# A change to a kernel

A Trainium2 kernel in raw Bass. Each change is traced through the code before it is run; then its result is given, and at the end why.

## The inputs

From the reference program:

~~~python
D_MODEL = 1024
BATCH = 1
SEQ = 512
DEPTH = 2
CONF_WIDTH = 512
CONF_KERNEL = 31
SC_WIDTH = 512
SC_KERNEL = 3
MLA_HEADS = 8
QK_NOPE = 64
QK_ROPE = 32
V_HEAD = 64
Q_LORA = 384
KV_LORA = 256
MLA_WIDTH = MLA_HEADS * V_HEAD
ROPE_THETA = 10000.0
Q_BLOCK = 128
N_BRANCH = 3
LN_EPS = 1e-5
RMS_EPS = 1e-6
DEEPNORM_ALPHA = (2 * DEPTH) ** 0.25
DEEPNORM_BETA = (8 * DEPTH) ** -0.25
ADA_SCALE = 0.5
IN_SIZES = (2 * CONF_WIDTH, CONF_WIDTH, 3 * SC_WIDTH, SC_WIDTH, Q_LORA, KV_LORA, QK_ROPE, MLA_WIDTH, N_BRANCH * D_MODEL)
D_IN = 2 * CONF_WIDTH + CONF_WIDTH + 3 * SC_WIDTH + SC_WIDTH + Q_LORA + KV_LORA + QK_ROPE + MLA_WIDTH + N_BRANCH * D_MODEL
CTX_LEN = 256
GRID_W = 64
N_MIXERS = 2
EXPAND = 2
D_INNER = EXPAND * D_MODEL
MLSTM_HEADS = 4
MLSTM_HEAD_DIM = D_INNER // MLSTM_HEADS
CHUNK = 64
CONV_K = 3
FOURIER_GROUPS = 8
FOURIER_GROUP_DIM = D_INNER // FOURIER_GROUPS
N_MLSTM_LAYERS = (DEPTH + 1) // 2
N_FOURIER_LAYERS = DEPTH // 2
EPS = 1e-6
H = MLSTM_HEADS
def setup_inputs(seed=0):
    out = dict(first_inputs(seed))
    for name, value in second_inputs(seed + 1).items():
        if name != "x":
            out[name + "_2"] = value
    return out
def setup_inputs(seed=0):
    import zlib
    import numpy as np
    out = dict(_drawn_inputs(seed))
    spreads = {}
    factors = {'b_ada': 8.0,
     'conv_a_w': 2.808,
     'conv_a_b': 8.0,
     'ln_a_g': 8.0,
     'ln_a_b': 8.0,
     'q_norm_g': 8.0,
     'kv_norm_g': 8.0,
     'w_uq': 8.0,
     'w_ukv': 4.372,
     'w_c_out': 4.558,
     'm_conv_b_2': 3.446,
     'm_b_i_2': 8.0}
    for name, (base, spread) in spreads.items():
        noise = np.random.default_rng([zlib.crc32(name.encode()), seed]).standard_normal(out[name].shape)
        drawn = base * np.exp(spread * noise) if base else spread * noise
        out[name] = __import__('jax').numpy.asarray(drawn.astype(out[name].dtype))
    for name, factor in factors.items():
        out[name] = (out[name] * factor).astype(out[name].dtype)
    return out
~~~

## The kernel

This version passes the check below. Parts that the changes do not touch are left out, as marked.

~~~python
from contextlib import ExitStack
import numpy as np
import concourse.bass as bass
from concourse import mybir
F32 = mybir.dt.float32
F32R = mybir.dt.float32r
I32 = mybir.dt.int32
ACT = mybir.ActivationFunctionType
ALU = mybir.AluOpType
AX = mybir.AxisListType.X
D = 1024
KT = D // 128
S = 512
# ... lines 14 to 17 left out
HEADS, NOPE, ROPE, VH = 8, 64, 32, 64
# ... lines 19 to 23 left out
CTX = 256
# ... lines 25 to 33 left out
HP = S // 2 + 2
EPS = 1e-6
BLK = 1024
# ... lines 37 to 61 left out
NVEC = _at
class Count:
    def __init__(self, known):
        self.n, self.at, self.known = 0, {}, known
# ... lines 66 to 71 left out
    def also(self, *label):
        assert label not in self.at, label
        self.at[label] = self.n
    def when(self, *label):
        return self.known[label] if self.known is not None else 1
def program(nc, io, known):
    ctx = ExitStack()
    with ctx:
        base = (nc.sbuf_base + 63) // 64 * 64
        names = [0]
        def at(offset, shape, dtype=F32):
            names[0] += 1
            return nc.alloc_sbuf_tensor_at(f"t{names[0]}_{offset}", list(shape), dtype, offset=base + offset)
        def sem(name):
            return ctx.enter_context(nc.semaphore(name))
        KB = 1024
        R_H, R_U, R_W = 0, 16 * KB, 48 * KB
        R_ADA, R_L, R_B = 84 * KB, 92 * KB, 122 * KB
        R_T, R_Q, R_V, R_C = 138 * KB, 148 * KB, 180 * KB, 196 * KB
        T = 2 * KB
# ... lines 92 to 96 left out
        ada_raw = [at(R_ADA + 4 * KB * i, [128, BLK]) for i in range(2)]
        q_lat, kv_lat = at(R_L, [128, 3, S]), at(R_L + 3 * T, [128, 2, S])
        qnH, qnL = at(R_L + 5 * T, [128, 3, S], F32R), at(R_L + 8 * T, [128, 3, S], F32R)
        knH, knL = at(R_L + 11 * T, [128, 2, S], F32R), at(R_L + 13 * T, [128, 2, S], F32R)
        PA = TAPS_A - 1
        a_pad, a_acc = at(R_L, [128, NA, PA + S]), at(R_L + 5 * T, [128, NA, S])
        aH, aL = at(R_L + 9 * T, [128, NA, S], F32R), at(R_L, [128, NA, S], F32R)
        sig = [at(R_L + (5 + i) * T, [128, S]) for i in range(4)] + [at(R_L + (13 + i) * T, [128, S]) for i in range(2)]
        bH, bL = at(R_B, [128, NA, S], F32R), at(R_B + 8 * KB, [128, NA, S], F32R)
        x_old = at(R_B, [128, KT, S])
        tmp = [at(R_T + T * i, [128, S]) for i in range(5)]
        b_pad = at(R_T + 3 * T, [128, TAPS_B - 1 + S])
        o_rows = at(R_L + 13 * T, [128, HEADS * VH])
# ... lines 110 to 116 left out
        ident, mask, ones = (at(R_C + T + 512 * i, [128, 128]) for i in range(3))
        vec = at(R_C + 2 * T, [128, NVEC])
        o_small = R_C + 2 * T + 4 * NVEC
        o_small += -o_small % 64
        c_in = at(o_small, [128, KT, 4])
        c_act = at(o_small + 128, [128, KT, 4])
        c_t = at(o_small + 256, [128, KT, 4])
        ada = at(o_small + 384, [128, 5, 3 * KT])
        o_small += 384 + 480 + 32
        eps_ln, eps_rms = at(o_small, [128, 1]), at(o_small + 32, [128, 1])
# ... lines 127 to 133 stand in the diff
        weights_hi, weights_lo = sem("weights_hi"), sem("weights_lo")
        raw_landed = [sem(f"raw_landed{i}") for i in range(RING)]
        ada_landed = [sem(f"ada_landed{i}") for i in range(2)]
        consts_landed, pos_landed, x_landed = sem("consts_landed"), sem("pos_landed"), sem("x_landed")
# ... lines 138 to 184 left out
        assert F0 + 24 * KB + 1056 <= R_C + T
# ... lines 186 to 197 left out
        AB = {key: BASE_A + i for i, key in enumerate(A_ORDER)}
# ... lines 199 to 204 left out
        cp, ca, cd = (Count(known and known[i]) for i in range(3))
        p, a, d = cp.mark, ca.mark, cd.mark
        P, A, Dn = cp.when, ca.when, cd.when
        def V(name, l=0, j=0, n=1):
            return vec[:, VEC[name, l] + j:VEC[name, l] + j + n]
# ... lines 210 to 218 left out
        def B_CG(l): return PER_LAYER * l + 39
        def B_Y(l): return PER_LAYER * l + 43
        def B_O(l): return PER_LAYER * l + 79
# ... lines 222 to 227 stand in the diff
            sp.dma_start(c_in[:], io["c_cols"]).then_inc(consts_landed, 16)
            sp.dma_start(vec[:], io["vectors"]).then_inc(consts_landed, 16)
            sp.dma_start(ident[:], io["ident"]).then_inc(consts_landed, 16)
            sp.dma_start(mask[:], io["causal"]).then_inc(consts_landed, 16)
            for r in range(RING):
                sp.dma_start(w_raw[r][:], io["blocks"][r]).then_inc(raw_landed[r], 16)
            with sp.Fori(1, NBLOCKS // RING) as i:
                for r in range(RING):
                    sp.wait_ge(weights_lo, i * RING + (r + 1 - RING))
                    sp.dma_start(w_raw[r][:], io["blocks"][i * RING + r]).then_inc(raw_landed[r], 16)
        @block.gpsimd
        def _(pool):
# ... lines 240 to 245 left out
        def _(act):
# ... lines 247 to 253 left out
                    act.activation(w_hi[b % RING][:], w_raw[b % RING][:], ACT.Copy).then_inc(weights_hi, 1)
                    split[0] += 1
            ada_sent = [0]
            def send_ada(n):
# ... lines 258 to 264 stand in the diff
                act.dma_start(x[:, j, :], io["x"][j]).then_inc(x_landed, 16)
            act.dma_start(tmp[0][:].bitcast(I32), io["positions"].partition_broadcast(128)).then_inc(pos_landed, 16)
            send_ada(2)
            act.wait_ge(consts_landed, 64)
            act.activation(c_t[:], c_in[:], ACT.Tanh, scale=0.5).then_inc(act_done, a("c_tanh"))
# ... lines 270 to 278 stand in the diff
                    if l:
                        act.wait_ge(pe_done, P("block", B_Y(l - 1) + 35))
                    act.activation(uH[:, j, :], tmp[j % 4][:], ACT.Copy).then_inc(act_done, a(l, "uH", j))
                if l:
# ... lines 283 to 285 left out
                def evac(dst, bank, label, step, func=ACT.Copy, **kw):
                    act.wait_ge(pe_done, P(*label))
                    act.activation(dst, bank, func, **kw).then_inc(act_done, a(*label))
                    if step is not None:
                        split_to(step + 1 + RING)
# ... lines 291 to 294 left out
                def square(dst, src, label, j, free):
                    if free is not None:
                        act.wait_ge(pe_done, P(*free))
                    act.activation(dst, src, ACT.Square).then_inc(act_done, a(*label, j))
# ... lines 299 to 344 left out
                def units(step, middle):
                    n = units_of(step)
# ... lines 347 to 351 left out
                        if n:
                            probs_unit()
                    ada_step(l, step)
                def ada_step(l, step):
# ... lines 356 to 364 stand in the diff
                        if j >= 2:
                            act.wait_ge(dve_done, Dn(l, "a", j - 2))
                        act.activation(tmp[j % 2][:], banks[0][:], ACT.Tanh, scale=0.5).then_inc(act_done, a(l, "a2", j))
                        split_to(B_A(l) + 2 * j + 1 + RING)
# ... lines 369 to 373 left out
                for j in range(NA):
                    for k, name in enumerate(("xb", "gc", "gb", "bg")):
# ... lines 376 to 449 left out
                for j in range(KT):
# ... lines 451 to 458 left out
                    if j == 0:
# ... lines 460 to 462 left out
                        for i in range(KT):
                            src = io["x"][i] if l == 0 else x_park[i]
                            act.dma_start(x_old[:, i, :], src).then_inc(x_back, 16)
# ... lines 466 to 496 left out
            def xm_evac(h, c):
# ... lines 498 to 502 left out
                if n >= 2:
                    act.wait_ge(xm_parked[c % 2], 16 * (n // 2))
                    act.wait_ge(dve_done, Dn("pads", *divmod(n - 2, NC)))
                    act.wait_ge(dve_done, Dn("xmL", *divmod(n - 2, NC)))
# ... lines 507 to 511 left out
                if n:
                    act.wait_ge(pe_done, P("gate_x", *divmod(n - 1, NC)))
                    act.wait_ge(dve_done, Dn("xmL", *divmod(n - 1, NC)))
# ... lines 515 to 531 left out
            for h in range(MH):
                if h + 1 < MH:
                    xm_evac(h + 1, 0)
                for e in range(NC):
                    act.wait_ge(pe_done, P("q", h, e))
                    act.activation(qH[:, e, :], banks[e % 2][:], ACT.Copy).then_inc(act_done, a("qH", h, e))
                    if h or e:
                        act.wait_ge(pe_done, P("gate_q", *divmod(NC * h + e - 1, NC)))
                        act.wait_ge(dve_done, Dn("qcL", *divmod(NC * h + e - 1, NC)))
# ... lines 541 to 575 left out
            act.activation(g_e[0:8, :], g_e[0:8, :], ACT.Ln, bias=ones[0:8, 0:1]).then_inc(act_done, a("g_ln"))
# ... lines 577 to 592 left out
            for h in range(MH):
# ... lines 594 to 618 left out
                for i in range(4):
                    weights_dir(i)
                    act.wait_ge(pe_done, P("o", h, i))
                    act.wait_ge(dve_done, Dn("ya", *divmod(NC * h + i - 1, NC)) if h or i else Dn("m_cols"))
# ... lines 623 to 628 left out
                    if h or i:
                        act.wait_ge(pe_done, P("pv", *divmod(4 * h + i - 1, 4)))
# ... lines 631 to 667 left out
            def fz_evac(g):
# ... lines 669 to 671 left out
                act.activation(f_b[:], banks[5][:, 0:HP], ACT.Copy, scale=V("not_first")).then_inc(act_done, a("f_b", g))
# ... lines 673 to 698 left out
        def _(dve):
            def wd(*label):
                dve.wait_ge(dve_done, Dn(*label) if label else cd.n)
            def wa(*label):
                dve.wait_ge(act_done, A(*label))
            def wp(*label):
                dve.wait_ge(pe_done, P(*label))
            def low(dst, src, hi, *label):
                dve.tensor_tensor(dst, src, hi.bitcast(F32), ALU.subtract).then_inc(dve_done, d(*label))
            def sigmoid_of(t):
                dve.tensor_scalar(t, t, 0.5, 0.5, ALU.mult, ALU.add).then_inc(dve_done, d())
                wd()
            dve.memset(ones[:], 1.0).then_inc(dve_done, d())
# ... lines 712 to 716 left out
            r_freq, r_phase, r_quarter, r_sign = (V("rope", 0, i)[64:128, :] for i in range(4))
# ... lines 718 to 721 left out
            dve.tensor_scalar(turn, ang, 1.0 / (2.0 * np.pi), r_phase, ALU.mult, ALU.add).then_inc(dve_done, d())
            magic = 12582912.0
            for c in (magic, -magic):
                wd()
                dve.tensor_scalar(turn, turn, c, None, ALU.add).then_inc(dve_done, d())
            for c in TWO_PI_PARTS:
                wd()
                dve.scalar_tensor_tensor(ang, turn, -c, ang, ALU.mult, ALU.add).then_inc(dve_done, d())
            wd()
            dve.tensor_scalar(ang, ang, r_quarter, None, ALU.add).then_inc(dve_done, d())
            wd()
            dve.tensor_scalar(ang, ang, 3.1415925, -3.1415925, ALU.min, ALU.max).then_inc(dve_done, d("rope_angle"))
            wa("c_tanh")
            dve.tensor_scalar(c_t[:], c_t[:], 0.5, 0.5, ALU.mult, ALU.add).then_inc(dve_done, d())
            wd()
# ... lines 737 to 750 stand in the diff
                    dve.wait_ge(x_landed, 16 * KT)
                wd()
                dve.tensor_scalar(scale1[:, 0, :], ada[:, l, KT:2 * KT], 1.0, None, ALU.add).then_inc(dve_done, d())
                wd()
                for j in range(KT):
                    if j >= 4:
                        wd(l, "uL", j - 4)
                    dve.tensor_scalar(tmp[j % 4][:], x[:, j, :], scale1[:, 0, j:j + 1], ada[:, l, j:j + 1],
                                      ALU.mult, ALU.add).then_inc(dve_done, d(l, "u", j))
# ... lines 760 to 768 left out
                for j in range(3):
                    dve.scalar_tensor_tensor(q_lat[:, j, :], q_lat[:, j, :], V("q_norm_g", l, j), tmp[2][:],
# ... lines 771 to 774 left out
                for j in range(2):
                    dve.scalar_tensor_tensor(kv_lat[:, j, :], kv_lat[:, j, :], V("kv_norm_g", l, j), tmp[3][:],
# ... lines 777 to 783 left out
                def rotate(dst, bank, *label):
# ... lines 785 to 788 left out
                    dve.tensor_tensor(dst, tmp[3][64:96, :], tmp[4][64:96, :], ALU.add).then_inc(dve_done, d(*label))
                wp(l, "k_rope")
                rotate(tmp[2][64:96, :], banks[1], l, "k_rope")
                if l:
                    wp(l - 1, "wo", KT - 1)
# ... lines 794 to 796 left out
                for h in range(HEADS):
                    wp(l, "q", h)
                    rotate(qf[64:96, h, :], banks[h % 2], l, "q_pe", h)
                wp(l, "v", 3)
# ... lines 801 to 804 left out
                def max_unit():
# ... lines 806 to 808 left out
                    wp(l, "s", u)
                    dve.tensor_tensor(s[:, i * 128:(i + 1) * 128], s[:, i * 128:(i + 1) * 128], mask[:], ALU.add).then_inc(dve_done, d())
# ... lines 811 to 815 left out
                def o_unit(u):
                    i, h = UNITS[u]
                    wp(l, "pv", u)
# ... lines 819 to 821 left out
                    if i and h == 0:
                        wp(l, "o_t", i - 1)
# ... lines 824 to 826 left out
                def o_turn(i):
                    wp(l, "o_t", i)
# ... lines 829 to 832 left out
                def conv_a(n):
                    while n and conv[0] < conv_ready[0] * TAPS_A:
                        j, k = conv[0] // TAPS_A, conv[0] % TAPS_A
                        src = a_pad[:, j, k:k + S]
                        if k == 0:
                            wd()
                            dve.tensor_scalar(a_acc[:, j, :], src, V("conv_a_w", l, j * TAPS_A), V("conv_a_b", l, j),
                                              ALU.mult, ALU.add).then_inc(dve_done, d(l, "tap", j, 0))
                        else:
                            wd(l, "tap", j, k - 1)
                            dve.scalar_tensor_tensor(a_acc[:, j, :], src, V("conv_a_w", l, j * TAPS_A + k), a_acc[:, j, :],
                                                     ALU.mult, ALU.add).then_inc(dve_done, d(l, "tap", j, k))
                        conv[0] += 1
                        n -= 1
                def units(step, middle):
                    n = units_of(step)
                    for k in range(max(n, 1)):
# ... lines 850 to 853 left out
                        if n and unit[0]:
                            o_unit(unit[0] - 1)
                            if unit[0] % HEADS == 0:
                                o_turn(unit[0] // HEADS - 1)
# ... lines 858 to 863 stand in the diff
                    units(2 * j, lambda: None)
                    def mid(j=j):
                        wa(l, "a2", j)
                        sigmoid_of(tmp[j % 2][:])
                        wp(l, "a1", j)
# ... lines 869 to 872 left out
                for j in range(NA):
                    units(8 + 4 * j, lambda: None)
                    def mid(j=j):
                        wa(l, "xb", j)
                        wp(l, "gc", j)
# ... lines 878 to 882 left out
                        if j == 0:
                            wp(l, "v", 3)
                        else:
                            wa(l, "bH", j - 1)
                        w = lambda k: V("conv_b_w", l, TAPS_B * j + k)
                        dve.tensor_scalar(tmp[2][:], b_pad[:, 0:S], w(0), None, ALU.mult).then_inc(dve_done, d())
                        for k in (1, 2):
                            wd()
                            dve.scalar_tensor_tensor(tmp[2][:], b_pad[:, k:k + S], w(k), tmp[2][:], ALU.mult, ALU.add).then_inc(dve_done, d())
                    units(9 + 4 * j, mid)
                    def mid(j=j):
                        wp(l, "gb", j)
# ... lines 895 to 901 left out
                    def mid(j=j):
# ... lines 903 to 907 left out
                        cd.also(l, "bsilu", j)
# ... lines 909 to 937 left out
                for j in range(NA):
                    dve.tensor_tensor(a_acc[:, j, :], a_acc[:, j, :], tmp[2][:], ALU.mult).then_inc(dve_done, d())
                    wd()
                    dve.tensor_scalar(a_acc[:, j, :], a_acc[:, j, :], V("ln_a_g", l, j), V("ln_a_b", l, j),
                                      ALU.mult, ALU.add).then_inc(dve_done, d(l, "a_norm", j))
# ... lines 943 to 951 left out
                for j in range(KT):
                    c = 3 * (j % 2)
                    for k in range(3):
                        wa(l, "mg", j, k)
                        dve.tensor_scalar(sig[c + k][:], sig[c + k][:], 0.5, 0.5, ALU.mult, ALU.add).then_inc(dve_done, d())
                    if j % 2 == 0:
                        continue
                    for jj in (j - 1, j):
# ... lines 960 to 966 left out
                        dve.tensor_tensor(sig[c][:], sig[c][:], sig[c + 1][:], ALU.add).then_inc(dve_done, d())
                        wd()
                        dve.tensor_tensor(sig[c][:], sig[c][:], sig[c + 2][:], ALU.add).then_inc(dve_done, d(l, "m", jj))
# ... lines 970 to 988 left out
            def norm_scales(row, g, label):
                dve.tensor_scalar(scale1[:, 0, :], ada[:, row, KT:2 * KT], 1.0, None, ALU.add).then_inc(dve_done, d())
                wd()
                dve.tensor_tensor(scale1[:, 1, :], scale1[:, 0, :], V("norm_g", 0, KT * g, KT), ALU.mult).then_inc(dve_done, d())
# ... lines 993 to 1005 left out
            def norm_low(j, hi, lo, cols, shift, label):
                wa(*label, "uH", j)
                dve.scalar_tensor_tensor(lo[:, j, :], tmp[3 + j % 2][:, 0:cols], shift(j), hi[:, j, :].bitcast(F32),
                                         ALU.add, ALU.subtract).then_inc(dve_done, d(*label, "uL", j))
# ... lines 1010 to 1026 left out
            def conv(h, c):
# ... lines 1028 to 1039 left out
                for n, (out, src, k) in enumerate(line_steps[:1] + steps[:3] + line_steps[1:2] + steps[3:6] + line_steps[2:] + steps[6:]):
                    if out is line and k == 3 or out is grid and k == 0:
                        dve.tensor_scalar(out, src, w(k), bias, ALU.mult, ALU.add).then_inc(dve_done, d())
                    else:
                        wd()
                        dve.scalar_tensor_tensor(out, src, w(k), out, ALU.mult, ALU.add).then_inc(dve_done, d())
# ... lines 1046 to 1094 left out
            for bank, lo, hi in ((banks[6], 0, CTX), (banks[7], CTX, SEQ)):
                wa("g_low", lo)
                dve.scalar_tensor_tensor(g_in[0:8, lo:hi], bank[0:8, 0:hi - lo], V("m_b_i")[0:8, :], g_in[0:8, lo:hi],
                                         ALU.add, ALU.add).then_inc(dve_done, d())
                dve.scalar_tensor_tensor(g_z[0:8, lo:hi], bank[32:40, 0:hi - lo], V("m_b_f")[32:40, :], g_z[32:40, lo:hi],
                                         ALU.add, ALU.add).then_inc(dve_done, d())
# ... lines 1101 to 1110 left out
            for k in range(2):
                for op, src, dst in ((ALU.add, g_lf, g_F[k]), (ALU.max, None, g_M[k])):
                    if op is ALU.max:
                        wd()
                        G = g_G if k == 0 else g_Mb
                        dve.tensor_tensor(G[0:8, :], g_in[0:8, :], g_F[k][0:8, :], ALU.subtract).then_inc(dve_done, d())
                        src = G
# ... lines 1118 to 1123 left out
                dve.tensor_tensor(g_m[k][0:8, :], g_F[k][0:8, :], g_M[k][0:8, :], ALU.add).then_inc(dve_done, d())
# ... lines 1125 to 1132 left out
            def diag(h, i):
# ... lines 1134 to 1136 left out
                for k, m in enumerate((mask, mask_b)):
                    dve.tensor_tensor(w_dir[:, k, d0:d0 + 128], g_row[:, k, d0:d0 + 128], m[:], ALU.add).then_inc(dve_done, d())
                cd.also("w_diag", h, i)
            def weigh(h, i):
# ... lines 1141 to 1144 left out
                for n, (k, lo, hi) in enumerate(((0, 0, d1), (1, 0, CTX), (1, d0, SEQ))):
                    dve.tensor_tensor_reduce(w_dir[:, k, lo:hi], w_dir[:, k, lo:hi], s_t[:, i, lo:hi], 1.0, 0.0,
                                             ALU.mult, ALU.add, den[:, n:n + 1]).then_inc(dve_done, d())
                wd()
                dve.tensor_tensor(den[:, 1:2], den[:, 1:2], den[:, 2:3], ALU.add).then_inc(dve_done, d())
# ... lines 1150 to 1168 left out
            for h in range(MH):
# ... lines 1170 to 1173 left out
                for i in range(4):
# ... lines 1175 to 1183 left out
                    dve.tensor_scalar(t2[0][:], t2[0][:], 0.5, 0.5, ALU.mult, ALU.add).then_inc(dve_done, d())
                    wa("z", h, i)
                    dve.tensor_scalar(t2[1][:], t2[1][:], 0.5, 0.5, ALU.mult, ALU.add).then_inc(dve_done, d())
# ... lines 1187 to 1189 left out
                    dve.scalar_tensor_tensor(y_a[:, i, :], t2[0][:], V("m_ln_w", 0, n), t2[1][:], ALU.mult, ALU.mult).then_inc(dve_done, d())
# ... lines 1191 to 1208 left out
                for c in range(NC):
# ... lines 1210 to 1214 left out
                    dve.tensor_tensor(t, t, y_b[:, c, :], ALU.add).then_inc(dve_done, d("y", h, c))
                    wa("yH", h, c)
                    low(yL[:, c, :], t, yH[:, c, :], "yL", h, c)
                for j in range(KT):
                    wp("out", h, j)
                    dve.scalar_tensor_tensor(x[:, j, :], banks[j % 2][:], ada[:, 2, 2 * KT + j:2 * KT + j + 1], x[:, j, :],
                                             ALU.mult, ALU.add).then_inc(dve_done, d("x2", h, j))
# ... lines 1222 to 1235 left out
            def fz_parts(g):
# ... lines 1237 to 1240 left out
                dve.tensor_tensor(f_t[:, 1, 0:n], banks[4][:, 0:n], f_b[:, 0:n], ALU.add).then_inc(dve_done, d())
# ... lines 1242 to 1264 left out
            for j in range(KT):
                wp("f_out", j)
                dve.scalar_tensor_tensor(x[:, j, :], banks[j % 2][:], ada[:, 4, 2 * KT + j:2 * KT + j + 1], x[:, j, :],
                                         ALU.mult, ALU.add).then_inc(dve_done, d("x3", j))
# ... lines 1269 to 1271 left out
            for j in range(KT):
                dve.scalar_tensor_tensor(x[:, j, :], x[:, j, :], V("norm_f", 0, j), f_rstd[:], ALU.mult, ALU.mult)\
                    .then_inc(dve_done, d("out", j))
        @block.tensor
        def _(pe):
# ... lines 1277 to 1283 left out
            def chunk(out, tiles, label, ends=()):
                for n, (b, s, xh, xl) in enumerate(tiles):
# ... lines 1286 to 1288 left out
                    mm = product(out, wh, wl, xh, xl, n == 0, n == len(tiles) - 1)
                    if b in ends and n + 1 < len(tiles) and tiles[n + 1][0] != b:
                        mm.then_inc(pe_done, p("block", b))
                mm.then_inc(pe_done, p(*label))
                if tiles[-1][0] in ends:
# ... lines 1294 to 1316 stand in the diff
                u_chunk(banks[1], B_QL(l) + 1, (l, "q_lat", 1))
                pe.wait_ge(act_done, A(l, "q_lat", 0))
                u_chunk(banks[0], B_QL(l) + 2, (l, "q_lat", 2))
                pe.wait_ge(act_done, A(l, "q_lat", 1))
# ... lines 1321 to 1352 left out
                for t in range(4):
                    pe.wait_ge(act_done, A(l, "v", t - 2) if t >= 2 else A(l, "k", 6 + t))
                    for k in range(2):
                        vh, vl = (w[(b + k) % RING][:].rearrange("p (h c) -> p h c", h=HEADS)[:, :, NOPE:] for w in (w_hi, w_lo))
                        xh, xl = knH[:, k, t * 128:(t + 1) * 128], knL[:, k, t * 128:(t + 1) * 128]
                        mm = product(banks[t % 2][:], xh, xl, vh, vl, k == 0, k == 1)
                    mm.then_inc(pe_done, p(l, "v", t))
                cp.also("block", b)
                cp.also("block", b + 1)
# ... lines 1362 to 1372 left out
                def pv_unit(u):
# ... lines 1374 to 1377 left out
                    for t in range(i + 1):
                        mm = pe.matmul(banks[6 if u % 2 else 2][:, 0:VH], prob_t[:, u % 2, t * 128:(t + 1) * 128],
                                       v_tok[:, t, h * VH:(h + 1) * VH], start=(t == 0), stop=(t == i))
                    mm.then_inc(pe_done, p(l, "pv", u))
                def turn_unit(u):
# ... lines 1383 to 1386 left out
                    for t in range(i + 1):
                        mm = pe.transpose(banks[5][:, t * 128:(t + 1) * 128], prob[:, u % 2, t * 128:(t + 1) * 128], ident[:])
                    mm.then_inc(pe_done, p(l, "probs_t", u))
                def turn_outputs(i):
                    pe.wait_ge(dve_done, Dn(l, "o", 8 * i + 7))
                    pe.wait_ge(act_done, A(l, "probs_t", 8 * i + 7))
                    for c in range(NA):
                        mm = pe.transpose(banks[5][:, c * 128:(c + 1) * 128], o_rows[:, c * 128:(c + 1) * 128], ident[:])
                    mm.then_inc(pe_done, p(l, "o_t", i))
                def units(step, middle):
                    n = units_of(step)
                    for k in range(max(n, 1)):
# ... lines 1399 to 1402 left out
                        if n:
                            u = unit[0]
                            if u:
                                pv_unit(u - 1)
                                if u % HEADS == 0:
                                    turn_outputs(u // HEADS - 1)
# ... lines 1409 to 1417 stand in the diff
                            pe.wait_ge(act_done, A(l, "a2", j - 1))
                        else:
                            pe.wait_ge(act_done, A(l, "v", 2))
                        u_chunk(banks[0], B_A(l) + 2 * j, (l, "a2", j))
# ... lines 1422 to 1427 left out
                for j in range(NA):
                    for k, name in enumerate(("xb", "gc", "gb", "bg")):
# ... lines 1430 to 1456 left out
                def merge(jj, k):
                    n = 3 * jj + k
                    b = B_Y(l) + 9 * (jj // 2) + 3 * (jj % 2) + k
                    pe.wait_ge(*((act_done, A(l, "mg", *divmod(n - 2, 3))) if n >= 2 else (dve_done, Dn(l, "csilu_", 2 + n))))
# ... lines 1461 to 1467 left out
                cp.also(l, "a_mean")
# ... lines 1469 to 1475 left out
                for q in range(4):
# ... lines 1477 to 1480 left out
                    for c in range(2):
                        jj = 2 * q + c
                        for k in range(3):
# ... lines 1484 to 1490 left out
                            if n >= 5:
                                pe.wait_ge(dve_done, Dn(l, "gy", *divmod(n - 5, 3)))
# ... lines 1493 to 1518 left out
            def pair(b, slots, lat, con, bank, label, free, end):
# ... lines 1520 to 1522 left out
                for n, s in enumerate(slots):
# ... lines 1524 to 1526 left out
                    mm = product(banks[2 + bank][:, 0:CTX], wh, wl, *con(n), first, last)
                mm.then_inc(pe_done, p(*label))
                if end:
                    cp.also("block", b)
            def gate(kt, lat, con, label, free):
# ... lines 1532 to 1535 left out
                for n in range(2):
                    pe.matmul(banks[7][:], w, lat[n], start=(first and n == 0), stop=(last and n == 1))
                    mm = pe.matmul(banks[6][:, 0:CTX], w, con[n], start=(first and n == 0), stop=(last and n == 1))
                mm.then_inc(pe_done, p(*label))
# ... lines 1540 to 1577 left out
            for h in range(MH):
# ... lines 1579 to 1598 left out
                for i in range(4):
                    if h or i:
                        pe.wait_ge(act_done, A("s", *divmod(4 * h + i - 1, 4)))
                    for k in range(NC):
                        qh, ql = qH[:, k, 128 * i:128 * (i + 1)], qL[:, k, 128 * i:128 * (i + 1)]
                        product(banks[4][:], qh, ql, kH[:, k, CTX:], kL[:, k, CTX:], k == 0, k == NC - 1)
                        mm = product(banks[5][:, 0:CTX], qh, ql, kH[:, k, 0:CTX], kL[:, k, 0:CTX], k == 0, k == NC - 1)
                    mm.then_inc(pe_done, p("scores", h, i))
# ... lines 1607 to 1614 left out
            for i in range(4):
                for k, rows in enumerate(g_M + g_m):
                    o = 32 * i + 8 * k
                    mm = pe.transpose(banks[0][:, o:o + 8], rows[0:8, CTX + 128 * i:CTX + 128 * (i + 1)], ident[0:8, 0:8])
            mm.then_inc(pe_done, p("cols"))
            for h in range(MH):
                pe.wait_ge(xm_back, 16 * NC * (h + 1))
                for t in range(6):
# ... lines 1623 to 1628 left out
                    for c in range(NC):
                        mm = pe.transpose(banks[t % 2][:, 128 * c:128 * (c + 1)], xm_t[:, c, 128 * t:128 * (t + 1)], ident[:])
                    mm.then_inc(pe_done, p("v_t", h, t))
# ... lines 1632 to 1639 left out
                for i in range(4):
# ... lines 1641 to 1652 left out
                    for t in range(6):
                        bank, o = (banks[2], t) if t < 2 else (banks[3], t - 2)
                        mm = pe.transpose(bank[:, 128 * o:128 * (o + 1)], p_sum[:, 128 * t:128 * (t + 1)], ident[:])
                    mm.then_inc(pe_done, p("p_t", h, i))
# ... lines 1657 to 1659 left out
                    for t in range(6):
                        mm = product(banks[4 + i % 2][:], ptH[:, 128 * t:128 * (t + 1)], ptL[:, 128 * t:128 * (t + 1)],
                                     vH[:, t, :], vL[:, t, :], t == 0, t == 5)
                    mm.then_inc(pe_done, p("pv", h, i))
                for c in range(NC):
                    pe.wait_ge(dve_done, Dn("h_y", h, c - 2) if c >= 2 else Dn("h_n", h, 3))
                    for i in range(4):
                        mm = pe.transpose(banks[4 + c % 2][:, 128 * i:128 * (i + 1)], h_c[:, i, 128 * c:128 * (c + 1)], ident[:])
                    mm.then_inc(pe_done, p("h_t", h, c))
# ... lines 1669 to 1681 left out
            def st1(g):
                pe.wait_ge(dve_done, Dn("f_uL", g, 1))
                for t in range(4):
                    if g or t >= 2:
                        pe.wait_ge(dve_done, Dn("f_yYL", *divmod(4 * g + t - 2, 4)))
                    for k in range(2):
                        mm = product(banks[2 + t % 2][:, 0:256], f_uH[:, k, 128 * t:128 * (t + 1)], f_uL[:, k, 128 * t:128 * (t + 1)],
                                     dft1H[:, k, :], dft1L[:, k, :], k == 0, k == 1)
                    mm.then_inc(pe_done, p("st1", g, t))
            def st2(g):
# ... lines 1692 to 1694 left out
                for bank, part, table in ((4, 0, 0), (5, 1, 4), (6, 1, 0)):
                    for t in range(4):
                        mm = product(banks[bank][:, 0:HP], f_yH[:, t, 128 * part:128 * (part + 1)], f_yL[:, t, 128 * part:128 * (part + 1)],
                                     dft2H[:, table + t, :], dft2L[:, table + t, :], t == 0, t == 3)
                mm.then_inc(pe_done, p("st2", g))
# ... lines 1700 to 1725 left out
def tiles_of(w):
    k, n = w.shape
    return w.reshape(k // 128, 128, n // 128, 128).transpose(2, 0, 1, 3)
def block_of(tiles):
    b = np.zeros((128, BLK), np.float32)
    for i, t in enumerate(tiles):
        b[:, i * 128:(i + 1) * 128] = t
    return b
def layer_blocks(g, l):
# ... lines 1735 to 1737 left out
    part = {n: w[:, off[i]:off[i + 1]] for i, n in enumerate(("a", "ag", "b", "bg", "q", "kv", "kr", "cg", "mg"))}
# ... lines 1739 to 1796 left out
def second_blocks(g):
    w = g["m_w_in_2"][0]
    xm, o, z = (tiles_of(w[:, i * E2:(i + 1) * E2]) for i in range(3))
    wif = g["m_w_if_2"][0].reshape(2, 3, MH, NC, 128, 2, MH)
    def gates(h):
        t = wif[:, :, h].transpose(3, 1, 2, 4, 0, 5).reshape(128, 3 * NC * 16)
        b = np.zeros((128, BLK), np.float32)
        b[:, :t.shape[1]] = t
        return b
    def square(m):
        t = tiles_of(m).reshape(-1, 128, 128)
        return [block_of(t[8 * i:8 * i + 8]) for i in range(2)]
    def x_block(h, c):
        return block_of(xm[NC * h + c])
# ... lines 1811 to 1816 left out
    wo = tiles_of(g["m_w_out_2"][0])
    for h in range(MH):
        for c in range(NC):
            out += [block_of(o[NC * h + c]), block_of(z[NC * h + c])]
        t = wo[:, NC * h:NC * (h + 1)].reshape(-1, 128, 128)
        out += [block_of(t[8 * i:8 * i + 8]) for i in range(4)]
    order = np.concatenate([np.r_[0:128, 128, 255:128:-1] + FD * q for q in range(FG)])
    w = g["f_w_in_2"][0]
    u, z = tiles_of(w[:, :E2]), tiles_of(w[:, E2:][:, order])
# ... lines 1826 to 1829 left out
    out += [block_of(t) for t in seq]
    for t in tiles_of(g["f_w_out_2"][0][order]):
        out += [block_of(t[:8]), block_of(t[8:])]
    return out
def second_layout(g):
    c, k = np.arange(FD)[:, None], np.arange(128)[None, :]
    ang = 2 * np.pi * (c * k % FD) / FD
    sines = np.sin(ang)
    sines[:, 0] = np.cos(np.pi * np.arange(FD))
    one = np.concatenate([np.cos(ang), sines], axis=1) / np.sqrt(FD)
    n, q = np.arange(S)[:, None], np.arange(HP)[None, :]
    ang = 2 * np.pi * (n * q % S) / S
    two = np.stack([np.cos(ang), np.sin(ang)]) / np.sqrt(S)
    dft = np.concatenate([one.reshape(2, 128, 256).transpose(1, 0, 2).reshape(128, -1),
                          two.reshape(8, 128, HP).transpose(1, 0, 2).reshape(128, -1)], axis=1)
    return {
        "ctx": np.ascontiguousarray(g["ctx_2"][0].T.reshape(KT, 128, CTX)),
        "dft": np.ascontiguousarray(dft.astype(np.float32)),
        "anticausal": np.where(np.arange(128)[None, :] >= np.arange(128)[:, None], 0.0, -1e30).astype(np.float32),
    }
def layout(inputs):
    g = {k: np.asarray(v) for k, v in inputs.items()}
# ... lines 1852 to 1858 stand in the diff
        "positions": np.ascontiguousarray(g["positions"][0]),
        "c_cols": np.ascontiguousarray(cs.reshape(KT, 128, 4).transpose(1, 0, 2)),
        "vectors": vectors,
        "blocks": np.stack(blocks),
        "w_ada": ada,
        "ident": np.eye(128, dtype=np.float32),
        "causal": np.where(np.arange(128)[None, :] <= np.arange(128)[:, None], 0.0, -1e30).astype(np.float32),
# ... lines 1866 to 1868 left out
def kernel(**inputs):
# ... lines 1870 to 1872 left out
    def build(known):
        nc = bacc.Bacc("TRN2", target_bir_lowering=False, num_devices=1)
        io = {n: nc.dram_tensor(n, a.shape, mybir.dt.from_np(a.dtype), kind="ExternalInput").ap() for n, a in arrays.items()}
        io["out"] = nc.dram_tensor("out", (KT, 128, S), F32, kind="ExternalOutput").ap()
        return nc, program(nc, io, known)
    _, counts = build(None)
    nc, _ = build(counts)
    r = run_bass_kernel_spmd(nc, [arrays], core_ids=[0])
    return np.ascontiguousarray(r.results[0]["out"].reshape(D, S).T)[None]
~~~

## The check

Each version is built for the chip and then run in the instruction-level simulator with its race detector on. The run must end, and the outputs must be finite and agree with the reference within bounds. A version can fail by a data race, a semaphore race, a deadlock, NaN or inf, wrong values, a read of memory that it has not written, or a refusal by the build. The simulator fills memory that was never written with NaN and refuses most reads of bytes that still belong to an earlier tile. The race detector takes semaphore waits and drains, with what follows from them, as order. Queue order serves between TensorE's matmuls and transposes, except in the row-tile case below; on another engine it does not order a compute instruction's write after an earlier compute instruction's read, whatever the distance. It also counts as data races, when nothing orders them, two engines on one PSUM bank and 32-partition quadrant, reads included; two matmuls from different row tiles of one tiling mode into one bank and quadrant; and two Pool instructions in which different Q7 cores both read or both write the same 16 partitions, the cores being counted from each operand's start partition. A wait on an engine's compute instruction covers its earlier compute instructions. Most reads of SBUF or PSUM bytes last written under another tensor's name are refused, padding included.

## Change 1, to the kernel above

~~~diff
--- before.py
+++ after.py
@@ -127,7 +127,9 @@
         scale1 = at(o_small + 64, [128, 2, KT])
         mx, nb, rs, ri = (at(o_small + 128 + 32 * i, [128, 2]) for i in range(4))
         o_small += 256
-        assert o_small <= 207 * KB, o_small
+        ada_acc = [at(o_small + T * i, [128, S]) for i in range(2)]
+        o_small += 2 * T
+        assert base + o_small <= nc.sbuf_usable_end, o_small
         banks = [ctx.enter_context(nc.psum_tensor(f"bank{i}", [128, 512], F32)) for i in range(8)]
         x_park = nc.dram_tensor("x_park", [KT, 128, S], F32, kind="Internal").ap()
         pe_done, act_done, dve_done = sem("pe_done"), sem("act_done"), sem("dve_done")
@@ -222,6 +224,7 @@
         UNITS = [(i, h) for i in range(4) for h in range(HEADS)]
         def units_of(step): return 1 if step < 24 else 2 if step < 28 else 0
         ADA_ORDER = [0, 1, 3, 2]
+        ADA_ROWS = {0: [(0, 0)], 1: [(1, 0)], 2: [(2, 1), (3, 2)], 3: [(4, 1)]}
         ADA_OUT = {(0, 11): 1, (0, 23): 2, (1, 23): 3}
         @block.sync
         def _(sp):
@@ -258,7 +261,7 @@
                 while ada_sent[0] < min(n, 4 * 24):
                     k = ada_sent[0]
                     if k >= 2:
-                        act.wait_ge(pe_done, P("ada", k - 2))
+                        act.wait_ge(dve_done, Dn("ada", k - 2))
                     act.dma_start(ada_raw[k % 2][:], io["w_ada"][ADA_ORDER[k // 24], k % 24]).then_inc(ada_landed[k % 2], 16)
                     ada_sent[0] += 1
             for j in range(KT):
@@ -270,9 +273,7 @@
             act.wait_ge(dve_done, Dn("rope_angle"))
             act.activation(rope[64:128, :], tmp[1][64:128, :], ACT.Sin).then_inc(act_done, a("rope_sin"))
             split_to(3)
-            for k in range(24):
-                act.wait_ge(pe_done, P("ada", k))
-                send_ada(k + 3)
+            send_ada(24 + 2)
             for l in range(L1):
                 for j in range(KT):
                     act.wait_ge(dve_done, Dn(l, "u", j))
@@ -356,9 +357,7 @@
                     per = 2 if l == 0 else 1
                     if step < 24:
                         for k in range(per * step, per * step + per):
-                            n = 24 + (48 if l else 0) + k
-                            act.wait_ge(pe_done, P("ada", n))
-                            send_ada(n + 3)
+                            send_ada(24 + (48 if l else 0) + k + 3)
                 for j in range(NA):
                     def mid(j=j):
                         act.wait_ge(pe_done, P(l, "a2", j))
@@ -737,14 +736,33 @@
             dve.tensor_tensor(c_act[:], c_t[:], c_in[:], ALU.mult).then_inc(dve_done, d("c_act"))
             wa("rope_sin")
             dve.tensor_scalar(rope[64:128, :], rope[64:128, :], r_sign, None, ALU.mult).then_inc(dve_done, d("rope"))
+            ada_n = [0]
+            def ada_part(blocks=1):
+                for _ in range(blocks):
+                    k = ada_n[0]
+                    m, part, two = ADA_ORDER[k // 24], k % 24 // 4, k % 4
+                    dve.wait_ge(ada_landed[k % 2], 16 * (k // 2 + 1))
+                    for i, (row, col) in enumerate(ADA_ROWS[m]):
+                        if two == 0 and k:
+                            wp("ada", *divmod(k // 4 - 1, 6))
+                        for t in range(2):
+                            src, c = ada_raw[k % 2][:, t * S:(t + 1) * S], c_act[:, 2 * two + t, col:col + 1]
+                            if two == 0 and t == 0:
+                                dve.tensor_scalar(ada_acc[i][:], src, c, None, ALU.mult).then_inc(dve_done, d())
+                            else:
+                                wd()
+                                dve.scalar_tensor_tensor(ada_acc[i][:], src, c, ada_acc[i][:], ALU.mult, ALU.add)\
+                                    .then_inc(dve_done, d())
+                    cd.also("ada", k)
+                    ada_n[0] += 1
             def ada_out(n):
-                wp("ada", 24 * n + 23)
-                view = banks[7][:, 0:96].rearrange("p (j c) -> p j c", c=4)
                 m = ADA_ORDER[n]
-                for row, col in {0: [(0, 0)], 1: [(1, 0)], 2: [(2, 1), (3, 2)], 3: [(4, 1)]}[m]:
-                    dve.tensor_tensor(ada[:, row, :], view[:, :, col], V("b_ada", m, 0, 24), ALU.add)\
-                        .then_inc(dve_done, d("ada", m, row))
+                wp("ada", n, 5)
+                for i, (row, col) in enumerate(ADA_ROWS[m]):
+                    dve.tensor_tensor(ada[:, row, :], banks[7][:, 24 * i:24 * (i + 1)], V("b_ada", m, 0, 24), ALU.add)\
+                        .then_inc(dve_done, d())
                 cd.also("ada_out", n)
+            ada_part(24)
             ada_out(0)
             for l in range(L1):
                 if l == 0:
@@ -858,6 +876,8 @@
                         if n:
                             unit[0] += 1
                     conv_a(CONV_RATE)
+                    if step < 24:
+                        ada_part(1 if l else 2)
                     if (l, step) in ADA_OUT:
                         ada_out(ADA_OUT[l, step])
                 for j in range(NA):
@@ -1294,23 +1314,19 @@
                     cp.also("block", tiles[-1][0])
             def u_chunk(bank, b, label):
                 chunk(bank[:], [(b, k, uH[:, k, :], uL[:, k, :]) for k in range(KT)], label, (b,))
-            ada_n = [0]
-            def ada_chunk():
-                k = ada_n[0]
-                pe.wait_ge(ada_landed[k % 2], 16 * (k // 2 + 1))
-                if k % 24 == 0 and k:
-                    pe.wait_ge(dve_done, Dn("ada_out", k // 24 - 1))
-                j = k % 24
-                for t in range(KT):
-                    mm = pe.matmul(banks[7][:, 4 * j:4 * j + 4], ada_raw[k % 2][:, t * 128:(t + 1) * 128],
-                                   c_act[:, t, :], start=(t == 0), stop=(t == KT - 1))
-                mm.then_inc(pe_done, p("ada", k))
-                ada_n[0] += 1
+            def ada_columns(n, part):
+                pe.wait_ge(dve_done, Dn("ada", 24 * n + 4 * part + 3))
+                if n and part == 0:
+                    pe.wait_ge(dve_done, Dn("ada_out", n - 1))
+                for i in range(len(ADA_ROWS[ADA_ORDER[n]])):
+                    for j in range(4):
+                        o = 24 * i + 4 * part + j
+                        mm = pe.matmul(banks[7][:, o:o + 1], ada_acc[i][:, 128 * j:128 * (j + 1)], ones[:, 0:1], start=True, stop=True)
+                mm.then_inc(pe_done, p("ada", n, part))
             def sum_rows(bank, tile, n, j, label):
                 pe.matmul(bank[:], ones[:], tile, start=(j == 0), stop=(j == n - 1)).then_inc(pe_done, p(*label))
-            pe.wait_ge(dve_done, Dn("c_act"))
-            for k in range(24):
-                ada_chunk()
+            for part in range(6):
+                ada_columns(0, part)
             for l in range(L1):
                 pe.wait_ge(dve_done, Dn(l, "uL", KT - 1))
                 u_chunk(banks[0], B_QL(l), (l, "q_lat", 0))
@@ -1409,9 +1425,9 @@
                                     pe.wait_ge(dve_done, Dn(l, "o_t", u // HEADS - 1))
                             turn_unit(u)
                             unit[0] += 1
-                    if step < 24:
-                        for _ in range(2 if l == 0 else 1):
-                            ada_chunk()
+                    if step < 24 and (step % 2 if l == 0 else step % 4 == 3):
+                        n = 72 + step if l else 24 + 2 * step + 1
+                        ada_columns(n // 24, n % 24 // 4)
                 for j in range(NA):
                     def mid(j=j):
                         if j:
@@ -1852,7 +1868,8 @@
     vectors = vectors_of(g)
     blocks = [b for l in range(L1) for b in layer_blocks(g, l)]
     blocks += second_blocks(g)
-    ada = np.stack([np.stack([block_of(t) for t in tiles_of(w)]) for w in (*g["w_ada"], *g["w_ada_2"])])
+    ada = np.stack([w.reshape(4, 2, 128, 6, S).transpose(3, 0, 2, 1, 4).reshape(24, 128, 2 * S)
+                    for w in (*g["w_ada"], *g["w_ada_2"])])
     cs = np.stack([g["c"][0], g["c_2"][0], g["c_ctx_2"], g["c"][0]], axis=-1)
     out = {
         "x": np.ascontiguousarray(g["x"][0].T.reshape(KT, 128, S)),
~~~

### Trace

1. Hunks in order.
 - Allocation: two `ada_acc` tiles [128, 512] F32 at the tail of SBUF, and a new bound `nc.sbuf_usable_end`.
 - `ADA_ROWS`: the row and column table gets a name.
 - `send_ada`: reuse of `ada_raw[k % 2]` now waits on `dve_done` at ("ada", k-2).
 - ACT prologue: `send_ada(24 + 2)` replaces a loop with PE waits.
 - ACT `ada_step`: its PE wait goes, and only the send remains.
 - DVE: `ada_part` accumulates weights times `c_act` into `ada_acc`; `ada_out` reads bank 7 in a new column order; `ada_part(24)` runs before the layers.
 - DVE `units`: one or two blocks per step.
 - PE: `ada_columns` sums `ada_acc` against `ones` into bank 7, and the wait on `Dn("c_act")` goes.
 - PE `units`: columns on every second step (l=0) or fourth step (l=1).
 - Host: `w_ada` is reordered.

2. Space. The growth is 2 * 2048 = 4096 bytes, after `vec`, whose `NVEC` is computed in lines left out. The total therefore cannot be formed. The new assert tests the real end of the memory, and nothing printed shows it failing.

3. Host layout. `reshape(4, 2, 128, 6, S)` indexes [two, t, p, part, s]. After `transpose(3, 0, 2, 1, 4)`, block k = 4*part + two holds column t*512 + s. DVE uses `part, two = k % 24 // 4, k % 4`, slices `t * S`, and takes `c_act[:, 2 * two + t, col]`; k=5 gives part 1, two 1, contraction tiles 2 and 3. The layouts agree.

4. Column sums. `ada_columns(n, part)` forms `ada_acc[:, 128j:128j+128].T @ ones[:, 0:1]`, a [128, 1] result, at column 24*i + 4*part + j. Part 5, j 3 gives column 23, or 47 for i=1. `ada_out` reads 24*i to 24*i+24. Each matmul is a complete group with `start=True`; the Trainium skill's PSUM page says first_mm clears bits and not data, so earlier columns keep their sums. `ones` is written by an early DVE memset, covered by the wait on Dn("ada", 3). The values agree.

5. Step mapping. For l=0, step 1 gives n = 27, so part (1, 0), needing blocks 24 to 27; DVE finishes 24, 25 at step 0 and 26, 27 at step 1. Step 11 gives 47, part (1, 5), and `ada_out(1)` follows at (0, 11). Step 23 gives 71, part (2, 5). For l=1, step 3 gives 75, part (3, 0), and step 23 gives 95, part (3, 5). The indices match.

6. Can an accumulator be overwritten while PE reads it? At two == 0, DVE waits `wp("ada", *divmod(k // 4 - 1, 6))`: k=4 gives (0, 0), k=24 gives (0, 5), k=72 gives (2, 5). PE's columns had waited for all four blocks of the previous part, so the earlier DVE writes are ordered too. `ada_acc[1]` is first written at k=72, for matrix 2. Within a part, every later multiply-add has `wd()` before it. This closes.

7. Does the ring deadlock? The prologue sends blocks 0 to 25; block 2 waits for DVE's ("ada", 0), which of the blocks needs only block 0's landing. At l=0, step s, `send_ada(n + 3)` sends up to n + 2 and waits on block n. For s=0 that needs blocks 24 and 25, already sent; for s=12, blocks 48 and 49 were sent at step 11. Step 23 sends up to 73, and l=1 starts at 72. In `ada_part`, DVE waits on PE only for the previous part. Each ring semaphore has one transfer in flight, since DVE waited for the landing before `ada` k-2 counted. Some PE and DVE lines between are left out; the printed ones form no cycle.

8. Bank 7. PE's part 0 of n ≥ 1 waits `Dn("ada_out", n - 1)`, and `ada_out` waits for part 5 of its own n. DVE reads and PE writes are ordered in both directions.

9. New reader: `c_act`. Before, only PE read it, behind `pe.wait_ge(dve_done, Dn("c_act"))`, now removed. Now DVE reads it as a [128, 1] pointer scalar. The neighbours in DVE order are: `dve.tensor_tensor(c_act[:], c_t[:], c_in[:], ...)` with its increment; `wa("rope_sin")`; the `rope` tensor_scalar; then, for k=0, `dve.wait_ge(ada_landed[0], 16)` and `dve.tensor_scalar(ada_acc[0][:], src, c, ...)`. Does anything make this first read wait for the write?
 - `wd()` stands only in the `else` branch, so t=0 of block 0 skips it.
 - `wp("ada", ...)` needs `k` nonzero.
 - `wa("rope_sin")` reaches ACT's Sin, which waited on `rope_angle`, an increment before c_act's, and ACT itself does not wait on c_act.
 - `ada_landed[0]` counts a DMA sent by `send_ada(2)`, before ACT's c_tanh; it orders nothing after c_act.

 No wait reaches c_act's increment.

10. Does queue order serve? The check takes waits and drains as order, and among compute instructions grants queue order only between TensorE's matmuls and transposes, except in the row-tile case. The Trainium skill's Vector engine page says the pipeline flush does not make a same-engine read after write safe, naming exactly a [P,1] statistic used as the next scalar operand. It also says one intervening DVE op removed the stale read on silicon; here the `rope` op intervenes, so the values are likely right. A detector that counts waits still has an unordered pair: the write of `c_act` and the read of `c_act[:, 0, 0:1]`. The second tensor op of block 0 has `wd()` and every later read is ordered by it.

11. Weighing. The layout, the indices, the ring and bank 7 close. The one open access is the first `tensor_scalar` of `ada_part`, which reads `c_act` behind no wait on its DVE producer; it is the same on every schedule. The surrounding code puts `wd()` before such dependent reads. The forecast is a data race on `c_act`, with doubt over whether the detector accepts the intervening instruction as order.

Verdict before the run: it fails with a data race (chance of passing: 36 in 100).

### Result

The version failed with a data race.

~~~text
RaceCondition: Single-core race (core 0)
READ(t58_207616_106) without proper synchronization with prior op WRITE(t58_207616_106) which is DVE instruction #15, but this READ is only synchronized with DVE instructions through #14.
Prior Instruction I-3966 : DVE TensorTensor wait:S[dve_done]>=14 out=[dt.float32@t58_207616_106_set:[[32, 128], [1, 32]]] in=[dt.float32@t59_207744_107_set:[[32, 128], [1, 32]], dt.float32@t57_207488_105_set:[[32, 128], [1, 32]]] op=AluOpType.mult  update:S[dve_done]++1
Current Instruction I-3970 : DVE TensorScalarPtr wait:S[ada_landed0]>=16 out=[dt.float32@t68_208640_116_set:[[512, 128], [1, 512]]] in=[dt.float32@t13_86016_61_set:[[1024, 128], [1, 512]], dt.float32@t58_207616_106_set:[[32, 128], [1, 1]]] op0=AluOpType.mult reverse0=False op1=AluOpType.bypass reverse1=False apply_transpose=False is_tensor_scalar_addr=False is_scalar_tensor_tensor=False is_tensor_tensor_scan=False negate_second_output=False  update:S[dve_done]++1
~~~

## Trying a fix

Step 9 found this: DVE instruction #15 is the `c_act` multiply (I-3966), and I-3970 is block 0's first `tensor_scalar`. It waits only on `ada_landed0` and is ordered on DVE through #14. One `wd("c_act")` before `ada_part(24)` supplies the missing order for every block.

~~~diff
--- before.py
+++ after.py
@@ -763,4 +763,5 @@
                         .then_inc(dve_done, d())
                 cd.also("ada_out", n)
+            wd("c_act")
             ada_part(24)
             ada_out(0)
~~~

The wait reaches the count of the `c_act` multiply before any scalar operand is read from it. It adds no increment, so counts stay, and its producer already stands earlier on the same engine, so it cannot deadlock. Steps 4 to 8 hold for values, accumulator reuse, ring and bank 7. What remains is a later fault that the first one hid, likely only where left-out PE, ACT and DVE lines meet inside `units`. Chance of passing: 88 in 100.

The patched version passed the check.

The pass confirms that the race on `c_act` is gone and that no second fault shows in the check; the patched version was not run on a chip. The patch cures the fault: `wd("c_act")` waits for the producer itself, not for the later `rope` multiply, and adds no increment. Nothing of the change is given up, and the printed lines show no other place to mend.

## Why change 1 failed

The deciding rule is the check's: a DVE read needs a wait or drain that covers the write, and queue order on DVE does not serve. Before the change, the printed reader was PE, protected by `pe.wait_ge(dve_done, Dn("c_act"))`, which the change took away with that reader.

On a chip (not run) harm is unlikely. The Trainium skill's Vector engine page measured that one intervening DVE op removes the stale scalar read, and `rope` intervenes. Its held() model, which no vendor document describes, also holds the first `tensor_scalar` of block 0: `rope[64:128]` starts in quadrant 2 and the new operands in quadrant 0. The checker does not count either as order.

The trace in hindsight. Step 9 decided it, by going through each wait before the first block-0 read. Step 10 rightly set the measured effect of the intervening `rope` op against the check's rule.

The doubt in step 11, whether the detector takes the intervening instruction as order, is settled: it does not. The patched version's pass supports the closures of steps 2 to 8 under the check. Step 7 rested partly on left-out lines, and said so.

To carry over. When a change moves the reading of a buffer from another engine onto the engine that writes it, check that every read, that of the first loop trip included, still has a wait or drain covering the write, directly or through what follows from other waits, because the old reader's wait goes with it and a wait in an `else` branch may skip that trip.
